# A change to a kernel

A Trainium2 kernel in Tile. Each change is traced through the code before it is run; then its result is given, and at the end why.

## The inputs

From the reference program:

~~~python
D_MODEL = 1024
BATCH = 1
SEQ = 512
DEPTH = 2
N_MIXERS = 2
BLOCK_Q = 128
EPS = 1e-6
FOX_HEADS = 16
FOX_HEAD_DIM = D_MODEL // FOX_HEADS
FOX_IN = 3 * D_MODEL + FOX_HEADS
FORGET_BIAS_INIT = 3.0
MLA_HEADS = 16
MLA_Q_RANK = 384
MLA_KV_RANK = 256
MLA_NOPE_DIM = 64
MLA_ROPE_DIM = 32
MLA_V_DIM = 64
MLA_QK_DIM = MLA_NOPE_DIM + MLA_ROPE_DIM
MLA_IN = MLA_Q_RANK + MLA_KV_RANK + MLA_ROPE_DIM
ROPE_THETA = 10000.0
N_GROUPS = 4
EXPERTS_PER_GROUP = 4
N_EXPERTS = N_GROUPS * EXPERTS_PER_GROUP
TOP_K_IN_GROUP = 2
D_EXPERT = 256
N_FOX_LAYERS = (DEPTH + 1) // 2
N_MLA_LAYERS = DEPTH // 2
DEPTH_2 = 1
CHUNK = 64
MIX_WIDTH = D_MODEL
CONV_WIDTH = MIX_WIDTH // 2
CONV_KSIZE = 31
RW_WIDTH = MIX_WIDTH - CONV_WIDTH
RW_HEAD_DIM = 64
RW_HEADS = RW_WIDTH // RW_HEAD_DIM
LORA_W = 64
LORA_A = 64
LORA_G = 128
RW_PROJ = 3 * RW_WIDTH + LORA_W + LORA_A + LORA_G
IN_PROJ = 2 * CONV_WIDTH + RW_PROJ
PEER_HEADS = 8
PEER_NKEYS = 128
PEER_TOPK = 16
PEER_QDIM = 256
LN_EPS = 1e-5
def setup_inputs(seed=0):
    out = dict(first_inputs(seed))
    for name, value in second_inputs(seed + 1).items():
        if name != "x":
            out[name + "_2"] = value
    return out
def setup_inputs(seed=0):
    import zlib
    import numpy as np
    out = dict(_drawn_inputs(seed))
    spreads = {}
    factors = {'b_ada': 3.082,
     'mix_norm': 7.409,
     'ffn_norm': 3.352,
     'fox_q_norm': 7.809,
     'fox_k_norm': 8.0,
     'mla_q_lat_norm': 8.0,
     'mla_kv_lat_norm': 8.0,
     'mla_q_norm': 8.0,
     'mla_k_norm': 8.0,
     'moe_b_grp': 8.0,
     'moe_b_rt': 8.0,
     'cond_b_2': 5.15,
     'conv_b_2': 8.0,
     'conv_ln_g_2': 55.103,
     'conv_ln_b_2': 200.0,
     'rw_w2_2': 38.852,
     'rw_a0_2': 8.0,
     'rw_kk_2': 61.047,
     'rw_ka_2': 35.507,
     'rw_rk_2': 4.498,
     'rw_lnx_g_2': 64.0,
     'rw_lnx_b_2': 200.0,
     'ln1_b_2': 2.804,
     'ln2_b_2': 2.781}
    for name, (base, spread) in spreads.items():
        noise = np.random.default_rng([zlib.crc32(name.encode()), seed]).standard_normal(out[name].shape)
        drawn = base * np.exp(spread * noise) if base else spread * noise
        out[name] = __import__('jax').numpy.asarray(drawn.astype(out[name].dtype))
    for name, factor in factors.items():
        out[name] = (out[name] * factor).astype(out[name].dtype)
    return out
~~~

## The kernel

This version passes the check below. Parts that the changes do not touch are left out, as marked.

~~~python
import contextlib
import functools
import itertools
import concourse.bass as bass
import concourse.tile as tile
from concourse import mybir
from concourse.masks import make_identity
F32 = mybir.dt.float32
F32R = mybir.dt.float32r
BF16 = mybir.dt.bfloat16
I32 = mybir.dt.int32
U32 = mybir.dt.uint32
AF = mybir.ActivationFunctionType
OP = mybir.AluOpType
# ... lines 15 to 17 left out
CAP = 104
KEPT = 4
T = 512
D = 1024
class Net:
    def __init__(self, nc, tc, ctx, A, out, dbg=None):
        self.nc, self.tc, self.ctx, self.A, self.out = nc, tc, ctx, A, out
        self.dbg = dbg or {}
        self.more, self.extra, self.turn, self.ND = None, {}, {}, 10
        self.holds, self.hold = [], None
        ec = ctx.enter_context
        self.cp = ec(tc.tile_pool(name="const", bufs=1))
        self.wp = ec(tc.tile_pool(name="wstream", bufs=1))
        self.xp = ec(tc.tile_pool(name="resid", bufs=1))
        self.sm = ec(tc.tile_pool(name="small", bufs=2))
        self.dram = ec(tc.tile_pool(name="dram", bufs=1, space=bass.MemoryType.DRAM))
        self.ps_acc = ec(tc.tile_pool(name="ps_acc", bufs=1, space=PSUM))
        self.ps = None
        self.consts()
    def psum(self, tag, bufs, shape=(128, 512), name=None):
        pool = self.ps_acc if tag == "acc" else self.ps
        return pool.tile(list(shape), F32, tag=tag, bufs=bufs, name=name or tag)
    def psum_pool(self, name):
        return self.tc.tile_pool(name=name, bufs=1, space=PSUM, reuse_waits="tile")
    def consts(self):
        nc, cp = self.nc, self.cp
        self.ident = cp.tile([128, 128], F32, name="ident")
# ... lines 45 to 55 left out
        self.before = cp.tile([128, 128], BF16, name="before")
        nc.gpsimd.affine_select(self.before, self.ones_b, pattern=[[1, 128]], base=0, channel_multiplier=-1,
                                compare_op=OP.is_gt, fill=0.0)
# ... lines 59 to 73 left out
    def wtile(self, tag, dt):
        k = self.turn[tag] = self.turn.get(tag, 0) + 1
        n = self.extra.get(tag, 0) if self.more else 0
        if n and k % (n + 4) >= 4:
            return self.more.tile([128, 1024], dt, tag=tag + "x", bufs=n, name=tag)
        return self.wp.tile([128, 1024], dt, tag=tag, bufs=4, name=tag)
    def raw(self, src):
        w = src.shape[-1]
        r = self.wtile("wraw", F32)
        self.nc.sync.dma_start(out=r[:, :w], in_=src)
        return r
    def weight(self, src, w=1024, eng=None):
        nc = self.nc
        eng = eng or nc.vector
        r = self.raw(src)
        hi = self.wtile("whi", F32R)
        lo = self.wtile("wlo", F32R)
        hold = self.holds.pop(0) if self.holds else self.hold
        with self.tc.issue_after(hold) if hold else contextlib.nullcontext():
            nc.scalar.activation(hi[:, :w], r[:, :w], AF.Copy)
        self.low = eng.tensor_tensor(lo[:, :w], r[:, :w], hi[:, :w].bitcast(F32), op=OP.subtract).ins
        return hi, lo
# ... lines 96 to 102 left out
    def rsqrt(self, x, n, name, bufs=2):
# ... lines 104 to 108 left out
        V = nc.vector
        V.tensor_scalar(t, x.bitcast(I32), 1, None, op0=OP.arith_shift_right)
        V.tensor_scalar(y.bitcast(I32), t, -1, 0x5F3759DF, op0=OP.mult, op1=OP.add)
        for _ in range(3):
# ... lines 113 to 130 left out
        for half in (1, 0):
# ... lines 132 to 149 left out
        ps = self.psum("misc", 1)
# ... lines 151 to 161 left out
        pt = self.psum("tr", 2)
# ... lines 163 to 170 left out
        for _ in range(n):
# ... lines 172 to 179 left out
        V = nc.vector
# ... lines 181 to 189 left out
        V = nc.vector
# ... lines 191 to 223 left out
    def modulate(self, x, r, a, sh, h, pool, bufs=3):
# ... lines 225 to 239 left out
    def rms_mod(self, x, gain, sc, sh, hp, pool, tiles=((0, 512),)):
# ... lines 241 to 252 left out
        ps = {}
# ... lines 254 to 294 left out
    def heads(self, quart, oT, pool, first=()):
        nc = self.nc
        ready, run, pt = [], [], []
        for k in range(1):
            pt.append([pool.tile([128, 13, 128], F32R, name=f"pt{k}{n}") for n in "hl"])
# ... lines 300 to 306 left out
        more = fill()
# ... lines 308 to 311 left out
        for _ in first:
# ... lines 313 to 326 left out
    def fox_cum(self, h, cq, ck, room, keep):
        nc, A = self.nc, self.A
# ... lines 329 to 348 left out
        pt = self.psum("tr", 2)
        for i in range(4):
            nc.tensor.transpose(pt[:, i * 16:(i + 1) * 16], xf[:, i * 128:(i + 1) * 128], self.ident[:16, :16])
        nc.vector.tensor_copy(lt, pt[:, :64].rearrange("p (a b) -> p a b", a=4))
        yield
# ... lines 354 to 361 left out
        for r in range(3):
            both = room[:16, r, :].bitcast(BF16)
# ... lines 364 to 368 left out
            if r < 2:
                nc.vector.tensor_tensor(t, t, part, op=OP.subtract)
    def fox_heads(self, h, oT, keep, pool):
        nc, A = self.nc, self.A
# ... lines 373 to 378 left out
        def quart(quart, ready):
            qk = []
            for which, g in ((0, gq), (1, gk)):
                ws = [self.weight(A["fox_w_in"][(4 * which + quart) * 2 + k]) for k in range(2)]
                raw = pool.tile([128, 4, 4, 64], F32, tag="qk_raw", bufs=4, name="qk_raw")
                ss = self.small([128, 4, 4], "qk_ss")
                for i in range(4):
                    ps = self.psum("acc", 2)[:, :256]
                    self.proj_tok(ps, h, ws, i)
# ... lines 388 to 390 left out
                    nc.vector.tensor_tensor(raw[:, i], ps.rearrange("p (a b) -> p a b", a=4),
                                            g[:, None, :].to_broadcast([128, 4, 64]), op=OP.mult)
                    yield
# ... lines 394 to 398 left out
                qk.append((raw, r))
            ws = [self.weight(A["fox_w_in"][(8 + quart) * 2 + k]) for k in range(2)]
            vh = pool.tile([128, 4, 256], F32R, tag="v_h", bufs=2, name="v_h")
            vl = pool.tile([128, 4, 256], F32R, tag="v_l", bufs=2, name="v_l")
            for i in range(4):
                ps = self.psum("acc", 2)[:, :256]
                self.proj_tok(ps, h, ws, i)
                nc.scalar.activation(vh[:, i, :], ps, AF.Copy)
                nc.vector.tensor_tensor(vl[:, i, :], ps, vh[:, i, :].bitcast(F32), op=OP.subtract)
                if i == 3:
                    ready += [functools.partial(prep, quart, hh, qk, vh, vl) for hh in range(4)]
                yield
        def prep(quart, hh, qk, vh, vl):
            st = []
            for which in range(2):
                raw, r = qk[which]
                two = pool.tile([128, 4, 2, 64], F32, tag="qk_two", bufs=3, name="qk_two")
                nc.gpsimd.tensor_tensor(two, raw[:, :, hh, None, :].to_broadcast([128, 4, 2, 64]),
                                        r[:, :, hh, None, None].to_broadcast([128, 4, 2, 64]), op=OP.mult)
                pt = self.psum("tr", 2)
                for i in range(4):
                    nc.tensor.transpose(pt[:, i * 128:(i + 1) * 128], two[:, i].rearrange("p a b -> p (a b)"), self.ident)
                a = pool.tile([128, 512], F32R, tag="qst" if which == 0 else "khh", bufs=2, name="st")
                nc.scalar.activation(a, pt, AF.Copy)
                st.append(a)
                if which == 0:
                    nc.vector.tensor_tensor(a[64:, :], pt[64:, :], a[64:, :].bitcast(F32), op=OP.subtract)
                else:
                    b = pool.tile([64, 512], F32R, tag="kl", bufs=2, name="kl")
                    nc.vector.tensor_tensor(b, pt[:64, :], a[:64, :].bitcast(F32), op=OP.subtract)
                    st.append(b)
            q, kk, kl = st
            def score(i, s, n):
                mm = nc.tensor.matmul
                e = slice(i * 128, (i + 1) * 128)
# ... lines 434 to 439 left out
            cs = slice(hh * 64, (hh + 1) * 64)
            return score, vh[:, :, cs], vl[:, :, cs]
        self.heads(quart, oT, pool, self.fox_cum(h, cq, ck, oT[:, 2:8], keep))
    def proj_tok(self, ps, h, ws, i):
        e = slice(i * 128, (i + 1) * 128)
# ... lines 445 to 447 left out
        for kd in range(nk):
            w = ws[kd // per]
            c = slice((kd % per) * n, (kd % per + 1) * n)
            self.mm3(ps, (h[0][:, kd, e], h[1][:, kd, e]), (w[0][:, c], w[1][:, c]), kd == 0, kd == nk - 1)
    def split(self, src, pool, tag):
# ... lines 453 to 456 left out
        for c in range(n):
            nc.scalar.activation(hi[:, c, :], src[:, c, :], AF.Copy)
            nc.vector.tensor_tensor(lo[:, c, :], src[:, c, :], hi[:, c, :].bitcast(F32), op=OP.subtract)
        return hi, lo
    def out_proj(self, x, oT, w, g1, pool, then=None):
        nc = self.nc
        o = self.split(oT, pool, "o")
        for c in range(8):
            wt = self.weight(w[c])
            ps = self.psum("acc", 2)
            for kd in range(8):
                e = slice(kd * 128, (kd + 1) * 128)
                self.mm3(ps, (wt[0][:, e], wt[1][:, e]), (o[0][:, kd, :], o[1][:, kd, :]), kd == 0, kd == 7)
            if then and c:
                then(c - 1)
            nc.vector.scalar_tensor_tensor(x[:, c, :], ps, g1[:, c:c + 1], x[:, c, :], op0=OP.mult, op1=OP.add)
        if then:
            then(7)
    def rope_tables(self, keep, pool):
        nc, A = self.nc, self.A
        V = nc.vector
# ... lines 478 to 487 left out
        for name, quarter in (("cos", 0.25), ("sin", 0.0)):
# ... lines 489 to 501 left out
            out.append(o)
        return out
    def rope(self, eng, x, cs, n, pool):
        c = cs[0][:, :, None, :].to_broadcast([128, 4, n, 16])
        s = cs[1][:, :, None, :].to_broadcast([128, 4, n, 16])
        x1, x2 = x[:, :, :, 0:16], x[:, :, :, 16:32]
        t = [pool.tile([128, 4, n, 16], F32, tag=f"rp{i}", bufs=1, name=f"rp{i}") for i in range(4)]
        eng.tensor_tensor(t[0], x1, c, op=OP.mult)
        eng.tensor_tensor(t[1], x2, s, op=OP.mult)
        eng.tensor_tensor(t[2], x1, s, op=OP.mult)
        eng.tensor_tensor(t[3], x2, c, op=OP.mult)
        eng.tensor_tensor(x1, t[0], t[1], op=OP.subtract)
        eng.tensor_tensor(x2, t[2], t[3], op=OP.add)
    def mla_load(self, ws, sh, shw, pool):
# ... lines 516 to 529 stand in the diff
                for kd in range(8):
                    b = [t[:, kd:kd + 1].to_broadcast([128, 128]) for t in sh]
                    c = slice((kd % 4) * 256, (kd % 4) * 256 + 256)
                    v = ws[k - 1 + kd // 4]
                    self.mm3(ps, b, (v[0][:, c], v[1][:, c]), kd == 0, kd == 7)
                nc.scalar.activation(shw[:, k // 2 * 256:k // 2 * 256 + 256], ps, AF.Copy)
                yield
    def mla_begin(self, stack, x, gain, mod):
        nc, A = self.nc, self.A
        V = nc.vector
        pool = stack.enter_context(self.pool("m_h", "right"))
# ... lines 541 to 543 left out
        V.tensor_tensor(sh[1], mod[:, 0:8], sh[0].bitcast(F32), op=OP.subtract)
        h = [pool.tile([128, 8, 512], F32R, name=n) for n in ("h_hi", "h_lo")]
        acc = self.keep.tile([128, 512], F32, tag="e_acc", bufs=1, name="m_acc")
        shw = pool.tile([128, 768], F32, name="m_shw")
        ws = []
        load = self.mla_load(ws, sh, shw, pool)
        self.begun = h, ws, acc, shw, load
        def then(c):
            nc.scalar.activation(h[0][:, c, :], x[:, c, :], AF.Copy, scale=a[:, c:c + 1])
            V.scalar_tensor_tensor(h[1][:, c, :], x[:, c, :], a[:, c:c + 1], h[0][:, c, :].bitcast(F32), op0=OP.mult,
                                   op1=OP.subtract)
            t = self.keep.tile([128, 512], F32, tag="e_sq", bufs=2, name="m_sq") if c else acc
# ... lines 556 to 562 stand in the diff
        h, ws, acc, shw, load = self.begun
        lat = room[:, 0:6, :].rearrange("p a b -> p (a b)").rearrange("p (a b) -> p a b", b=768)
        ss = pre.tile([128, 4, 4], F32, name="lat_ss")
        cuts = {0: [(0, 256, 0)], 1: [(0, 128, 1), (128, 256, 2)], 2: [(0, 128, 3)]}
# ... lines 567 to 574 stand in the diff
            return ps
        ps = project(0)
        for k, (g, i) in enumerate(rows):
            ahead = project(k + 1) if k < 11 else None
            if k == 0:
                rt = self.rms(x, None, acc)
            out = lat[:, i, g * 256:(g + 1) * 256]
            V.scalar_tensor_tensor(out, ps, rt[:, i:i + 1], shw[:, g * 256:(g + 1) * 256], op0=OP.mult, op1=OP.add)
            for a, b, col in cuts[g]:
                sq = room[:, 6 + k % 2, :]
# ... lines 585 to 598 left out
        for c in range(5):
            pt = self.psum("tr", 2)
            for i in range(4):
                nc.tensor.transpose(pt[:, i * 128:(i + 1) * 128], lat[:, i, c * 128:(c + 1) * 128], self.ident)
            nc.scalar.activation(lh[:, c, :], pt, AF.Copy, scale=gl[:, c:c + 1])
            V.scalar_tensor_tensor(ll[:, c, :], pt, gl[:, c:c + 1], lh[:, c, :].bitcast(F32), op0=OP.mult,
                                   op1=OP.subtract)
# ... lines 606 to 612 left out
        for i in range(4):
            sq = room[:, 6 + i % 2, :]
# ... lines 615 to 618 left out
    def mla_heads(self, lat, cs, oT, pool):
        nc, A = self.nc, self.A
        V = nc.vector
        cq, ckv, gq, gk, kss, kr = lat
        def quart(quart, ready):
            ws = [self.weight(A["mla_w_uq01"][quart], 768), self.weight(A["mla_w_uq2"][quart], 384)]
            rq = pool.tile([128, 4, 4, 96], F32, tag="qk_raw", bufs=4, name="rq")
            ss = self.small([128, 4, 4], "qk_ss")
            for i in range(4):
                ps = self.psum("acc", 2)[:, :384]
                self.proj_tok(ps, cq, ws, i)
# ... lines 630 to 634 left out
                yield
# ... lines 636 to 641 left out
            ws = [self.weight(A["mla_w_ukv"][quart])]
# ... lines 643 to 646 left out
            for i in range(4):
                ps = self.psum("acc", 2)
                self.proj_tok(ps, ckv, ws, i)
# ... lines 650 to 655 left out
                V.tensor_tensor(vl[:, i, :], ps[:, 256:], vh[:, i, :].bitcast(F32), op=OP.subtract)
                if i < 3:
                    yield
# ... lines 659 to 666 left out
            yield
        def prep(hh, rq, rk, vh, vl):
            st = []
            for src in (rq, rk):
                pt = self.psum("tr", 2)
                for i in range(4):
                    nc.tensor.transpose(pt[:96, i * 128:(i + 1) * 128], src[:, i, hh, :], self.ident)
                a = pool.tile([96, 512], F32R, tag="qh" if src is rq else "kh", bufs=2, name="st")
                b = pool.tile([96, 512], F32R, tag="ql" if src is rq else "kl", bufs=2, name="st")
                nc.scalar.activation(a, pt[:96, :], AF.Copy)
                V.tensor_tensor(b, pt[:96, :], a.bitcast(F32), op=OP.subtract)
                st.append((a, b))
            q, k = st
            def score(i, s, n):
                e = slice(i * 128, (i + 1) * 128)
# ... lines 682 to 684 left out
            c = slice(hh * 64, (hh + 1) * 64)
# ... lines 686 to 688 left out
        V = self.nc.vector
        m = pool.tile([128, n], F32, name=name + "_m")
        V.tensor_reduce(m, x, axis=AX.X, op=OP.max)
# ... lines 692 to 695 left out
        V.tensor_reduce(f, e, axis=AX.X, op=OP.max)
# ... lines 697 to 699 left out
        nc, A = self.nc, self.A
# ... lines 701 to 705 left out
    def moe_begin(self, stack, x, gain, mod, loads):
        nc = self.nc
        V = nc.vector
        wr, br = loads
        keep = self.keep = stack.enter_context(self.pool("e_l", "right"))
# ... lines 711 to 715 left out
        pt = self.psum("S", 2)
        lt = keep.tile([128, 512], F32, tag="e_row", bufs=1, name="lt")[:20]
        self.begun = acc, a, pt, br
        def then(c):
# ... lines 720 to 726 left out
            if c == 7:
                self.holds = [self.early] * 3
                nc.scalar.activation(lt, pl[:20, :], AF.Copy)
                for i in range(4):
                    nc.tensor.transpose(pt[:, i * 20:(i + 1) * 20], lt[:, i * 128:(i + 1) * 128], self.ident[:20, :20])
            if c == 0:
                ps = self.psum("tr", 2)
# ... lines 734 to 737 left out
        return then
    def moe_route(self, r, keep, pool):
        nc, A = self.nc, self.A
        V = nc.vector
        _, _, pt, br = self.begun
# ... lines 743 to 749 left out
        V.tensor_tensor(ge, gl, gm[:, :, None].to_broadcast([128, 4, 4]), op=OP.subtract)
        nc.scalar.activation(ge, ge, AF.Exp)
        gs = pool.tile([128, 4], F32, name="gs")
        V.tensor_reduce(gs, ge, axis=AX.X, op=OP.add)
# ... lines 754 to 759 left out
        V.scalar_tensor_tensor(ig, o1, NEG, ig, op0=OP.mult, op1=OP.add)
        m2, o2 = self.first_max(ig, 4, 4, pool, "e2")
        dm = pool.tile([128, 4], F32, name="dm")
        V.tensor_tensor(dm, m2, m1, op=OP.subtract)
        nc.scalar.activation(dm, dm, AF.Exp)
        den = pool.tile([128, 4], F32, name="den")
        V.scalar_tensor_tensor(den, dm, 1.0, gs, op0=OP.add, op1=OP.mult)
# ... lines 767 to 771 left out
        for k, o in enumerate((o1, o2)):
# ... lines 773 to 786 left out
        ent = keep.tile([128, 8, 16, 3], F32, name="ent")
        mf = mk.rearrange("p k a g j -> p (k a) (g j)")
        V.tensor_tensor(ent, mf[:, :, :, None].to_broadcast([128, 8, 16, 3]),
                        val.rearrange("p k a v -> p (k a) v")[:, :, None, :].to_broadcast([128, 8, 16, 3]), op=OP.mult)
        pos = keep.tile([128, 8], F32, name="pos")
# ... lines 792 to 794 left out
        V.tensor_reduce(pos, mf, axis=AX.X, op=OP.add)
        cnt = pool.tile([128, 1], F32, name="cnt")
        V.tensor_reduce(cnt, pp[:, 64:80], axis=AX.X, op=OP.max)
        ci = keep.tile([128, 1], I32, name="cnt_i")
        V.tensor_copy(ci, cnt)
        return ent, pos, ci
    def moe_list(self, ent, pos, b, keep, pool):
        nc = self.nc
        V = nc.vector
        io = pool.tile([128, CAP], F32, tag="l_io", name=f"io{b}")
        nc.gpsimd.iota(io, pattern=[[1, CAP]], base=CAP * b, channel_multiplier=0, allow_small_or_imprecise_dtypes=True)
        at = pool.tile([128, 8, CAP], F32, tag="l_at", name=f"at{b}")
        V.tensor_tensor(at, io[:, None, :].to_broadcast([128, 8, CAP]), pos[:, :, None].to_broadcast([128, 8, CAP]),
                        op=OP.is_equal)
        ps = self.psum("pv", 1)
        for k in range(8):
            nc.tensor.matmul(out=ps[:CAP, :48], lhsT=at[:, k, :], rhs=ent[:, k].rearrange("p a b -> p (a b)"),
# ... lines 812 to 821 left out
    def moe_rows(self, hf, pool, dram, name):
        nc = self.nc
        rows = dram.tile([T, D], F32, name=name)
        for i in range(4):
            r = pool.tile([128, D], F32, tag="h_row", bufs=4, name="h_row")
            for b in range(2):
                pt = self.psum("S" if b else "tr", 2)
                for c in range(4):
                    nc.tensor.transpose(pt[:, c * 128:(c + 1) * 128], hf[:, b * 4 + c, i * 128:(i + 1) * 128], self.ident)
# ... lines 831 to 834 left out
            nc.scalar.dma_start(out=rows[i * 128:(i + 1) * 128, :], in_=r)
        return rows
    def moe_block(self, l, e, lists, rows, y, pool, first=False, kept=None):
        nc, A = self.nc, self.A
        tok, row, wt = lists[0][:, 0, e:e + 1], lists[0][:, 1, e:e + 1], lists[1][:, e:e + 1]
        V = nc.vector
        idc = self.ident[:CAP, :CAP]
        hg = pool.tile([128, D], F32, tag="hg", bufs=2, name="hg")[:CAP]
        nc.gpsimd.indirect_dma_start(out=hg, out_offset=None, in_=rows[:, :],
                                     in_offset=bass.IndirectOffsetOnAxis(ap=tok, axis=0))
        yield
        gh = pool.tile([128, 8 * CAP], F32R, tag="gh", bufs=2, name="gh")
        gl = pool.tile([128, 8 * CAP], F32R, tag="gl", bufs=2, name="gl")
        for b in range(2):
            pt = self.psum("tr", 2)
            for c in range(4):
                nc.tensor.transpose(pt[:, c * CAP:(c + 1) * CAP], hg[:, (b * 4 + c) * 128:(b * 4 + c + 1) * 128], idc)
            f = slice(b * 4 * CAP, (b + 1) * 4 * CAP)
            nc.scalar.activation(gh[:, f], pt[:, :4 * CAP], AF.Copy)
            V.tensor_tensor(gl[:, f], pt[:, :4 * CAP], gh[:, f].bitcast(F32), op=OP.subtract)
        yield
        pa = self.psum("acc", 2)[:CAP]
        for k in range(4):
            if k == 2:
                yield
            w = self.weight(A["moe_w_gu"][l, e, k], eng=nc.gpsimd if k == 3 or (first and k < 3) else None)
            for j in range(2):
                c = slice((k * 2 + j) * CAP, (k * 2 + j + 1) * CAP)
                f = slice(j * 512, (j + 1) * 512)
# ... lines 864 to 868 left out
        yield
        pt = self.psum("tr", 2)
# ... lines 871 to 875 left out
        V.tensor_tensor(dl, pt[:, :2 * CAP], dh.bitcast(F32), op=OP.subtract)
        yield
        py = [self.psum("S", 2)[:CAP] for _ in range(2)]
        for k in range(2):
            w = self.weight(A["moe_w_dn"][l, e, k], eng=nc.gpsimd if k else None)
            c = slice(k * CAP, (k + 1) * CAP)
            for j in range(2):
                f = slice(j * 512, (j + 1) * 512)
                self.mm3(py[j], (dh[:, c], dl[:, c]), (w[0][:, f], w[1][:, f]), k == 0, k == 1)
        if kept is not None:
            yh, yl = (pool.tile([CAP, D], F32R, tag=n, bufs=2, name=n) for n in ("yk_h", "yk_l"))
            for j in range(2):
                f = slice(j * 512, (j + 1) * 512)
                nc.scalar.activation(yh[:, f], py[j], AF.Copy)
                V.tensor_tensor(yl[:, f], py[j], yh[:, f].bitcast(F32), op=OP.subtract)
            at = pool.tile([CAP, T], F32R, tag="yk_at", bufs=2, name="yk_at")
            V.tensor_scalar(at, self.tokens[:CAP], lists[2][:, e:e + 1], None, op0=OP.is_equal)
            kept.append((yh, yl, at))
            return
        ys = pool.tile([128, D], F32, tag="ys", bufs=2, name="ys")[:CAP]
        nc.scalar.activation(ys[:, :512], py[0], AF.Copy)
        V.tensor_copy(ys[:, 512:], py[1])
        nc.gpsimd.indirect_dma_start(out=y[:, :], out_offset=bass.IndirectOffsetOnAxis(ap=row, axis=0), in_=ys,
                                     in_offset=None, bounds_check=2 * T - 1, oob_is_err=False)
    def moe_blocks(self, *a, first=False, kept=None, late=None):
        run = [self.moe_block(a[0], e, *a[1:], first=first and e == 0,
                              kept=kept if kept is not None and e >= 16 - KEPT else None) for e in range(16)]
        side = []
        for e in range(-2, 17):
            for k in (0, -1, 1, 0, -1, 2):
                if 0 <= e + k < 16:
                    next(run[e + k], None)
                for g in side:
                    next(g, None)
            if late:
                side += late(e - 1)
        for g in side:
            for _ in g:
                pass
    def moe_add(self, kept, x, g, then=None):
        nc = self.nc
        for c in range(8):
            ps = self.psum("acc", 2)
            e = slice(c * 128, (c + 1) * 128)
            for k, (yh, yl, at) in enumerate(kept):
                nc.tensor.matmul(out=ps, lhsT=yh[:, e], rhs=at, start=k == 0, stop=False)
                nc.tensor.matmul(out=ps, lhsT=yl[:, e], rhs=at, start=False, stop=k == len(kept) - 1)
            if then and c:
                then(c - 1)
            nc.vector.scalar_tensor_tensor(x[:, c, :], ps, g[:, c:c + 1], x[:, c, :], op0=OP.mult, op1=OP.add)
            yield
        if then:
            then(7)
    def moe_zero(self, y, pool):
        nc = self.nc
# ... lines 931 to 963 stand in the diff
        nc = self.nc
        self.hold = None
        n = nc.values_load(cnt[0:1, 0:1], min_val=0, max_val=T)
        with self.tc.If(n > CAP * b):
            if b == 1:
                self.moe_zero(y, pool)
            lists = self.moe_list(ent, pos, b, pool, pool)
            self.moe_blocks(l, lists, rows, y, pool)
            self.moe_rest(l, b + 1, cnt, ent, pos, rows, y, pool, mix)
            if b == 1:
                for _ in mix():
                    pass
    def moe_layer(self, l, x, gain, mod, begin):
        nc = self.nc
        V = nc.vector
        dram = self.dram
        keep = self.keep
        g2 = mod[:, 40:48]
        self.extra = dict(wraw=10, whi=3, wlo=3)
        room = self.room = contextlib.ExitStack()
        self.more = room.enter_context(self.pool("e_w", "right"))
        for t in ("wraw", "whi", "wlo"):
            self.turn[t] = 3
        y = dram.tile([2 * T, D], F32, name=f"y{l}")
        with self.pool("e_h") as p:
            acc, a, _, _ = self.begun
            self.moe_zero(y, p)
            h = p.tile([128, 8, 512], F32, name="h_f")
            r = self.rms(x, None, acc)
            ent, pos, cnt = self.moe_route(r, keep, p)
            lists = self.moe_list(ent, pos, 0, keep, p)
            holds, self.holds = self.holds, []
            for k in range(2):
                e = slice(256 * k, 256 * k + 256)
                self.modulate(x[:, :, e], r[:, 2 * k:2 * k + 2], a, mod[:, 24:32], [h[:, :, e]], p)
            rows = self.moe_rows(h, p, dram, f"rows{l}")
            self.holds = holds
        with self.pool("e_blk") as p:
            self.tokens = keep.tile([128, T], F32, tag="e_row", bufs=1, name="tokens")
            nc.gpsimd.iota(self.tokens, pattern=[[1, T]], base=0, channel_multiplier=0,
# ... lines 1004 to 1014 stand in the diff
            for _ in self.moe_add(kept[2:4], x, g2, then):
                pass
    def pool(self, name, side=None):
        return self.tc.tile_pool(name=name, bufs=1, reuse_waits="tile", **({"side": side} if side else {}))
    def fox_layer(self, x, gain, mod, then):
        with self.pool("f_o") as po:
            oT = po.tile([128, 8, 512], F32, name="oT")
            with self.pool("f_h") as ph:
                with self.pool("f_pre") as pre:
                    h = self.rms_mod(x, gain, mod[:, 8:16], mod[:, 0:8], ph, pre)
                with self.pool("f_heads") as p:
                    self.fox_heads(h, oT, ph, p)
            with self.pool("f_out") as p:
                self.out_proj(x, oT, self.A["fox_w_out"], mod[:, 16:24], p, then=then())
    def mla_layer(self, x, mod, cs, stack, then):
        with self.pool("m_o") as po:
            oT = po.tile([128, 8, 512], F32, name="oT")
            with self.pool("m_lat") as pl:
                with stack, self.room, self.pool("m_pre2") as pre:
# ... lines 1034 to 1036 left out
            with self.pool("m_out") as p:
                self.out_proj(x, oT, self.A["mla_w_out"], mod[:, 16:24], p, then=then())
    def add_sums(self, sums, x, c, n):
        self.nc.tensor.matmul(out=sums, lhsT=self.ones.to_broadcast([128, 128]), rhs=x[:, c, :], start=c == 0, stop=c == n - 1)
    def center(self, x, n, out, pool, eps, sums=None):
        nc = self.nc
        V = nc.vector
        f = 128.0 * n
        if sums is None:
            sums = self.psum("acc", 2)
            for c in range(n):
                self.add_sums(sums, x, c, n)
        st = self.psum("acc", 2)
        for c in range(n):
            V.scalar_tensor_tensor(out[:, c, :], sums, -1.0 / f, x[:, c, :], op0=OP.mult, op1=OP.add)
# ... lines 1052 to 1056 left out
        pt = self.psum("misc", 1)
        for i in range(4):
            nc.tensor.transpose(pt[:, i:i + 1], row[:, i * 128:(i + 1) * 128], self.ident[:1, :1])
# ... lines 1060 to 1065 left out
    def adaln(self, x, sc, sh, xc, h, pool, sums=None):
# ... lines 1067 to 1070 left out
        rb = self.center(x, 8, xc, pool, 1e-5, sums)
# ... lines 1072 to 1080 left out
    def proj_feat(self, src, h, n=T, eng=None):
        w = self.weight(src, eng=eng)
        ps = self.psum("acc", 2)
        for kd in range(8):
            e = slice(kd * 128, (kd + 1) * 128)
# ... lines 1086 to 1094 left out
        nc.scalar.activation(out, ps, AF.Copy, scale=om)
        nc.vector.scalar_tensor_tensor(out[:, 1:], ps[:, :511], mu, out[:, 1:], op0=OP.mult, op1=OP.add)
    def head_rows(self, v, pool):
        nc = self.nc
        pt = self.psum("tr", 2)
        for i in range(4):
            nc.tensor.transpose(pt[:2, i * 128:(i + 1) * 128], v[:, 2 * i:2 * i + 2], self.ident)
        r = pool.tile([2, 512], F32, tag="hrow", bufs=2, name="hrow")
        nc.scalar.activation(r, pt[:2, :], AF.Copy)
        ps = self.psum("misc", 1)
        nc.tensor.matmul(out=ps, lhsT=self.sel2, rhs=r, start=True, stop=True)
        return ps
    def head_sums(self, sq, st):
        for i in range(4):
            self.nc.tensor.matmul(out=st[:, 2 * i:2 * i + 2], lhsT=sq[:, i * 128:(i + 1) * 128], rhs=self.half,
                                  start=True, stop=True)
    def second_consts(self, pool):
        nc = self.nc
        self.half = pool.tile([128, 2], F32, name="half")
        nc.vector.memset(self.half, 0.0)
        for j in range(2):
            nc.vector.memset(self.half[64 * j:64 * j + 64, j:j + 1], 1.0)
# ... lines 1117 to 1127 left out
        nc.vector.scalar_tensor_tensor(self.cent, self.block1, -1.0 / 64, self.ident, op0=OP.mult, op1=OP.add)
# ... lines 1129 to 1135 left out
        nc.vector.tensor_tensor(self.strict, self.incl, self.ident, op=OP.subtract)
        nc.vector.tensor_copy(self.mask3[:, 0:128], self.incl)
        nc.vector.tensor_copy(self.mask3[:, 256:384], self.incl)
    def conv_in(self, h, room, sg):
        nc = self.nc
        self.u = []
        for c in range(4):
            u = room[:, c * 542:(c + 1) * 542]
            nc.gpsimd.memset(u[:, :30], 0.0)
            pb = self.proj_feat(self.A["w_in2"][4 + c], h, eng=nc.gpsimd)
            nc.scalar.activation(sg, pb, AF.Sigmoid)
            pa = self.proj_feat(self.A["w_in2"][c], h, eng=nc.gpsimd)
            nc.vector.tensor_tensor(u[:, 30:], pa, sg, op=OP.mult)
            self.u.append(u)
            yield
    def conv_taps(self, acc, room, after):
        nc = self.nc
        V = nc.vector
        cw, cb = self.conv_w
        ND = self.ND
        for c in range(4):
            u = self.u[c]
            tap = lambda j: (u[:, j:j + 512], cw[:, c, j:j + 1])
            sums = room[:, 2168:2680]
            with self.tc.issue_after(after):
                V.tensor_scalar(acc[:, c, :], tap(0)[0], tap(0)[1], cb[:, c:c + 1], op0=OP.mult, op1=OP.add)
            nc.scalar.activation(sums, tap(30)[0], AF.Copy, scale=tap(30)[1])
            for j in range(ND, 30):
                t = room[:, 2680 + j % 2 * 512:3192 + j % 2 * 512]
                nc.scalar.activation(t, tap(j)[0], AF.Copy, scale=tap(j)[1])
                nc.gpsimd.tensor_tensor(sums, sums, t, op=OP.add)
# ... lines 1167 to 1169 left out
                yield
            V.tensor_tensor(acc[:, c, :], acc[:, c, :], sums, op=OP.add)
            yield
# ... lines 1173 to 1181 left out
    def rwkv_in(self, h, keep, fin, room, pool):
        nc, A = self.nc, self.A
        V = nc.vector
# ... lines 1185 to 1205 left out
        be = keep.tile([128, 4, 512], F32, name="be")
# ... lines 1207 to 1270 left out
        pt = self.psum("tr", 2)
# ... lines 1272 to 1276 left out
        V = nc.vector
# ... lines 1278 to 1281 left out
                nc.tensor.matmul(out=ps[:, g * 128:(g + 1) * 128], lhsT=s["be"][r0:r0 + 64, c, g * 128:(g + 1) * 128],
                                 rhs=s["ar"][r0:r0 + 64, c, g, 0, :], start=True, stop=True)
# ... lines 1284 to 1306 left out
    def rwkv_pair(self, s, xbd, vt, g, c, outs, pool):
        nc = self.nc
        V = nc.vector
        mm = nc.tensor.matmul
        wc, be, ka, ar = s["wc"][:, c, 4 * g:4 * g + 4], s["be"][:, c], s["ka"][:, c], s["ar"][:, c, g]
        ge = slice(g * 128, (g + 1) * 128)
        big = lambda name, shape, bufs=2: pool.tile([128] + shape, F32, tag=name, bufs=bufs, name=name)
        half = lambda j: slice(64 * j, 64 * j + 64)
        pt = self.psum("tr", 2)
# ... lines 1316 to 1376 left out
    def rwkv_scan(self, s, xbd, vt, y, pool):
        nc = self.nc
        V = nc.vector
# ... lines 1380 to 1382 left out
        rows = lambda hd: (slice((hd % 2) * 64, (hd % 2) * 64 + 64), hd // 2)
# ... lines 1384 to 1409 left out
    def rwkv_out(self, yr, s_sgd, bv, pool):
        nc = self.nc
        V = nc.vector
        lg = self.load_cols(pool, "rw_lnx_g")
        lb = self.load_cols(pool, "rw_lnx_b")
        g2 = self.load_cols(pool, "rw_g2")
# ... lines 1416 to 1431 left out
    def second_begin(self, x):
        sums = self.begun = self.psum("pv", 1)
        return iter(()), lambda c: self.add_sums(sums, x, c, 8)
    def second_mix(self, x, mod):
        nc = self.nc
        sums = self.begun
        V = nc.vector
# ... lines 1439 to 1482 left out
        V = self.nc.vector
        V.max(out=v[:, 0:8], in_=x)
        V.max_index(out=i[:, 0:8], in_max=v[:, 0:8], in_values=x)
        y = pool.tile([128, w], F32, tag=f"t16_{w}", bufs=2, name="t16")
        V.match_replace(out=y, in_to_replace=v[:, 0:8], in_values=x, imm_value=-3.0e38)
        V.max(out=v[:, 8:16], in_=y)
        V.max_index(out=i[:, 8:16], in_max=v[:, 8:16], in_values=y)
    CAND = ((0, 1, 16, 0), (1, 1, 8, 16), (2, 1, 5, 24), (3, 1, 4, 29), (4, 1, 3, 33), (5, 3, 2, 36), (8, 8, 1, 42))
    def peer_top(self, h, v1, i1, cv, ci, pool):
        nc, A = self.nc, self.A
        V = nc.vector
        for m in range(16):
            hd, half = m // 2, m % 2
# ... lines 1496 to 1518 left out
        V = nc.vector
# ... lines 1520 to 1529 left out
        V.tensor_reduce(mx, g, axis=AX.X, op=OP.add)
# ... lines 1531 to 1537 left out
        for r0, n, w, at in self.CAND:
# ... lines 1539 to 1590 left out
    def peer_gates(self, trip, gd, pool):
        nc = self.nc
        V = nc.vector
        io = pool.tile([128, 128], F32, name="io")
        nc.gpsimd.iota(io, pattern=[[1, 128]], base=0, channel_multiplier=0, allow_small_or_imprecise_dtypes=True)
        tr = trip.rearrange("p a b c -> p a (b c)")
        for blk in range(12):
            st = pool.tile([128, 128, 32], F32, tag="stage", bufs=2, name="stage")
            for oc in range(4):
                t0 = blk * 32 + oc * 8
                a1 = pool.tile([128, 8, 128], F32, tag="a1", bufs=2, name="a1")
                for t in range(8):
# ... lines 1603 to 1607 left out
                    else:
                        eng = V if t < 3 else nc.gpsimd
# ... lines 1610 to 1622 left out
    def peer_layer(self, x, mod):
        nc, A = self.nc, self.A
        V = nc.vector
# ... lines 1626 to 1629 left out
        with self.pool("p_keep") as keep:
# ... lines 1631 to 1656 left out
            with self.pool("p_run") as p, self.psum_pool("ps_y") as py:
# ... lines 1658 to 1678 left out
                def fetch(a):
# ... lines 1680 to 1693 left out
                    hl = p.tile([128, 384], F32R, tag="hid_l", bufs=2, name="hid_l")
# ... lines 1695 to 1710 left out
                for a in range(128):
                    hh, hl, w, low = nxt
# ... lines 1713 to 1730 left out
        V = nc.vector
# ... lines 1732 to 1754 left out
    def peer_out(self, y, y3, grow, xr, pool):
        nc, A = self.nc, self.A
        V = nc.vector
# ... lines 1758 to 1761 left out
        for tiles in ((3,), (0, 1, 2)):
# ... lines 1763 to 1765 left out
            rows = []
# ... lines 1767 to 1789 left out
        nc, A = self.nc, self.A
# ... lines 1791 to 1913 left out
~~~

## The check

Each version is built for the chip and then run in the instruction-level simulator with its race detector on. The run must end, and the outputs must be finite and agree with the reference within bounds. A version can fail by a data race, a semaphore race, a deadlock, NaN or inf, wrong values, a read of memory that it has not written, or a refusal by the build. The simulator fills memory that was never written with NaN and refuses most reads of bytes that still belong to an earlier tile. Tile gives a tile its slot at its first write; tiles of one tag take their slots in the order in which the code first writes them, while other ready work may be reordered; a deadlock over slots is found when the kernel is built.

## Change 1, to the kernel above

~~~diff
--- before.py
+++ after.py
@@ -516,14 +516,7 @@
         nc, A = self.nc, self.A
         V = nc.vector
         for k in range(6):
-            if k < 2:
-                r = self.raw(A["mla_w_in"][k])
-                w = [pool.tile([128, 1024], F32R, name=f"m_w{n}{k}") for n in "hl"]
-                nc.scalar.activation(w[0], r, AF.Copy)
-                V.tensor_tensor(w[1], r, w[0].bitcast(F32), op=OP.subtract)
-                ws.append(w)
-            else:
-                ws.append(self.weight(A["mla_w_in"][k], eng=nc.gpsimd if k % 2 else V))
+            ws.append(self.weight(A["mla_w_in"][k], eng=nc.gpsimd if k % 2 else V))
             yield
             if k % 2:
                 ps = self.psum("misc", 1)[:, :256]
@@ -556,7 +549,7 @@
             nc.scalar.activation(t, x[:, c, :], AF.Square)
             if c:
                 nc.gpsimd.tensor_tensor(acc, acc, t, op=OP.add)
-        return itertools.islice(load, 3), then
+        return itertools.islice(load, 2), then
     def mla(self, x, cs, room, pool, pre):
         nc, A = self.nc, self.A
         V = nc.vector
@@ -567,8 +560,8 @@
         rows = [(g, i) for g in range(3) for i in range(4)]
         def project(k):
             g, i = rows[k]
-            if i == 0 and g:
-                for _ in range(3):
+            if i == 0:
+                for _ in range(3 if g else 1):
                     next(load)
             ps = self.psum("acc", 2)[:, :256]
             self.proj_tok(ps, h, ws[2 * g:2 * g + 2], i)
@@ -931,33 +924,36 @@
         z = pool.tile([128, D], F32, tag="hg", bufs=2, name="y_zero")
         nc.gpsimd.memset(z, 0.0)
         nc.sync.dma_start(out=y.rearrange("(a p) d -> p a d", p=128), in_=z[:, None, :].to_broadcast([128, 8, D]))
-    def moe_mix(self, x, y, g, pool):
+    def moe_mix(self, x, y, g, pool, more=None):
         nc = self.nc
         V = nc.vector
         ab = []
         for i in range(4):
-            a = pool.tile([128, D], F32, tag="hg", bufs=2, name="y1")
-            b = pool.tile([128, D], F32, tag="ys", bufs=2, name="y2")
+            p, tags = (pool, ("hg", "ys")) if i < 2 or more is None else (more, ("y1", "y2"))
+            a, b = (p.tile([128, D], F32, tag=t, bufs=2, name=t) for t in tags)
             nc.sync.dma_start(out=a, in_=y[i * 128:(i + 1) * 128, :])
             nc.sync.dma_start(out=b, in_=y[T + i * 128:T + (i + 1) * 128, :])
             ab.append((a, b))
-            if i % 2 == 0:
-                continue
+            if more is None:
+                yield from self.moe_mix1(x, i, a, b, g)
+        if more is not None:
+            for i in range(4):
+                yield from self.moe_mix1(x, i, *ab[i], g)
+    def moe_mix1(self, x, i, a, b, g):
+        nc = self.nc
+        V = nc.vector
+        e = slice(i * 128, (i + 1) * 128)
+        V.tensor_tensor(a, a, b, op=OP.add)
+        for half in range(2):
+            pt = self.psum("tr", 2)
+            for j in range(4):
+                c = half * 4 + j
+                nc.tensor.transpose(pt[:, j * 128:(j + 1) * 128], a[:, c * 128:(c + 1) * 128], self.ident)
+            for j in range(4):
+                c = half * 4 + j
+                V.scalar_tensor_tensor(x[:, c, e], pt[:, j * 128:(j + 1) * 128], g[:, c:c + 1], x[:, c, e],
+                                       op0=OP.mult, op1=OP.add)
             yield
-            for i in (i - 1, i):
-                e = slice(i * 128, (i + 1) * 128)
-                a, b = ab[i]
-                nc.gpsimd.tensor_tensor(a, a, b, op=OP.add)
-                yield
-                for half in range(2):
-                    pt = self.psum("tr", 2)
-                    for j in range(4):
-                        c = half * 4 + j
-                        nc.tensor.transpose(pt[:, j * 128:(j + 1) * 128], a[:, c * 128:(c + 1) * 128], self.ident)
-                    for j in range(4):
-                        c = half * 4 + j
-                        V.scalar_tensor_tensor(x[:, c, e], pt[:, j * 128:(j + 1) * 128], g[:, c:c + 1], x[:, c, e],
-                                               op0=OP.mult, op1=OP.add)
     def moe_rest(self, l, b, cnt, ent, pos, rows, y, pool, mix):
         if CAP * b >= T:
             return
@@ -1004,11 +1000,13 @@
                            allow_small_or_imprecise_dtypes=True)
             kept = []
             mix = lambda: self.moe_mix(x, y, g2, p)
-            late = lambda e: [self.moe_add(kept[0:2], x, g2)] if e == 13 else [mix()] if e == 14 else []
+            late = lambda e: [self.moe_add(kept[0:2], x, g2)] if e == 13 else []
             self.moe_blocks(l, lists, rows, y, p, first=True, kept=kept, late=late)
             self.more = None
             room.close()
             side, then = begin(room)
+            for _ in self.moe_mix(x, y, g2, p, room.enter_context(self.pool("e_t", "right"))):
+                next(side, None)
             for _ in side:
                 pass
             self.moe_rest(l, 1, cnt, ent, pos, rows, y, p, mix)
~~~

### Trace

1. The diff, in order.
 - `mla_load`: for k = 0 and 1 the dedicated tiles `m_wh0`, `m_wl0`, `m_wh1`, `m_wl1` (four of 4 KiB per partition in `m_h`) go away. All six weights now come from `self.weight`, tags `whi` and `wlo`.
 - `mla_begin`: `islice(load, 3)` becomes `islice(load, 2)`.
 - `project`: at g = 0, i = 0 it now advances `load` once; other groups still advance it three times.
 - `moe_mix`: a `more` pool and tags `y1`, `y2`; loads are split from arithmetic, which moves to `moe_mix1`; the add of `a` and `b` moves from GpSimd to Vector.
 - `moe_layer`: the mix leaves `late` and runs after `begin(room)`, with a new pool `e_t` on the right, entered on `room`.

2. Generator positions. The trips of `mla_load` yield thus: k=0 yields 1; k=1 yields 2 after the weight and 3 after the `misc` matmuls; k=2 yields 4; k=3 yields 5 and 6; k=4 yields 7; k=5 yields 8 and 9.
 The slice of 2 stops with `ws` of length 2 and no shift product. `project(0)` then calls `next(load)` once, which runs the `misc` matmuls over `ws[0]`, `ws[1]` and writes `shw[:, 0:256]`. `project(4)` takes yields 4, 5, 6 and `project(8)` takes 7, 8, 9. No `next` passes the ninth yield, so no StopIteration.

3. Is `shw` written before its first read? The read is `shw[:, g * 256:(g + 1) * 256]` in the loop body at k = 0, after `project(0)` and `project(1)`. The write at k//2 = 0 covers columns 0 to 255 and is emitted inside `project(0)`. Groups 1 and 2 get columns 256 to 767 from `project(4)` and `project(8)`, emitted at loop k = 3 and 7, before their reads at 4 and 8. The question closes on `for _ in range(3 if g else 1)`.

4. Consumption of `side`. `for _ in self.moe_mix(...): next(side, None)` yields twice per i, eight times in all. The first two calls load weights 0 and 1; the rest return None. An islice that is exhausted does not pull a third item from `load`, so the position in step 2 holds. For the second program `side` is `iter(())`, and `next` with a default is harmless.

5. Do weights 0 and 1 survive until used? `self.more = None` stands before `begin(room)`, so `wtile` has n = 0 and takes `wp` slots, four per tag. `ws[0]` and `ws[1]` hold two of the `whi` and two of the `wlo` slots from the mix until `project(0..3)` in `mla`. Between lies `moe_rest` with its `If` blocks, whose `moe_blocks` asks for 16 × 6 = 96 weights per level.
 Can those starve? Inside a block each weight is followed at once by its own users: `w = self.weight(A["moe_w_gu"]...)` and then the j loop, or `moe_w_dn` followed by `self.mm3(py[j], ...)`. The user of one weight is emitted before the next weight. With slots drawn from those free, two remaining slots suffice; a third weight waits only for matmuls already emitted. No wait inside the `If` has to reach the projections after it. A strict ring that insisted on the slot of `ws[0]` would stall, but allocation is from a free pool. This closes with that remaining exposure.

6. Later weights in `mla`. At `project(4)` the row projections 0 to 3 over `ws[0:2]` are already emitted, so weights 2 and 3 take the two other slots. At `project(8)` rows 4 to 7 over `ws[2:4]` are emitted and the first pair is dead. Four slots carry the six weights without a cycle.

7. Operand legality of the new weights. k = 0 uses Vector and k = 1 GpSimd for the `lo` subtraction; all operands are SBUF. The Trainium skill's PSUM page bars GpSimd only from PSUM. Width is 1024 by default, so `c` up to 1024 and the `proj_tok` slices are filled. The ScalarE copy now sits under `issue_after(hold)` if `self.hold` is set; any such instruction was traced earlier, so the edge points backwards. Where `hold` is assigned is left out.

8. `moe_mix` with `more`. i = 0, 1 take `hg` and `ys` in `p`, two slots each; i = 2, 3 take `y1` and `y2` in `e_t`, two slots each. All eight tiles are live at once and eight slots exist, so no load waits for arithmetic emitted after it. Older `hg` and `ys` users belong to finished expert generators. Shapes are 128 × 1024, fully written by `y[i*128:...]` and `y[T + i*128:...]`.
 With `more=None`, inside the `If`, each i loads and then runs `moe_mix1` before the next; two slots suffice. Each `ab[i]` pairs with its own i, so columns of `x` match.

9. Is `y` complete when read? Experts 12 to 15 go to `kept` and do not scatter. Experts 0 to 11 scatter inside `moe_blocks`, which finishes before the mix is emitted. Loads of the DRAM tile therefore follow both `moe_zero` and the scatters in traced order, and Tile adds the waits. In the overflow path `moe_zero(y)` comes after the mix loads, a tracked write after read.

10. Updates to `x`. `moe_add(kept[0:2])`, the mix and `moe_add(kept[2:4], x, g2, then)` are all additions on Vector; `then` still runs last, so the MLA input sees every contribution exactly once. Mixing was removed from `late` and added once, so there is no double count.

11. `moe_mix1` engines. `V.tensor_tensor(a, a, b)` takes two SBUF inputs starting at partition 0, the same quadrant, so the hang described for Vector on different quadrants does not apply. The transposes write 4 × 128 columns of one `tr` bank, and Vector reads one PSUM input per instruction. PSUM tags do not grow. The shift product in `misc` is copied out by ScalarE before `rms` is traced.

12. Space. `e_t` is 2 tags × 2 slots × 4096 = 16384 bytes per partition; the removed `m_w` tiles are 4 × 4096 = 16384. While `m_h` is open the right side is unchanged. For the second program `e_w` (16 × 4096 bytes) has closed before `e_t` opens, so its peak is not raised inside `moe_layer`.

13. Pool order. `room.close()` precedes `begin(room)`; an ExitStack can be entered again. After the first MoE, `with stack, self.room` closes `room` first (`e_t`, then `m_h`), then `stack`: last in, first out. After the second MoE `begin` leads to `second_begin`, which opens no pool, but `e_t` stays on `room`. Where that `room` is closed lies in left-out lines; if `e_l` closed below an open `e_t`, the build could object. The printed lines do not show this.

14. Weighing. No printed line gives a race, stale read or wrong index. The riskiest new access is the read of `ws[0]` and `ws[1]` after the `If`; it closes on the `mm3` calls that directly follow each weight in `moe_block`, leaving two slots enough. The residual risks are the unseen close of `e_t` (build refusal) and slots held across the `If` (deadlock). The forecast is a pass, with moderate confidence.

Verdict before the run: it passes the check (chance of passing: 66 in 100).

### Result

The version deadlocked.

~~~text
DeadlockException: Deadlock detected!
Tile whi_6673 (needed by I-6622, BassTileConditionalBlock from kernel.py::963) is waiting for a slot of tag 'whi' (without tag= or offset=, a tile's tag is its name) of pool 'wstream' (bufs=4); only 2 of that tag's slots are held (by whi_6532, whi_6547), but this control-flow block can't start until as many are free as its body uses.
If the tiles on a line above must be live at the same time, raise bufs= for their tag or give some of them another tag.
  line 1907, in kernel: with tile.TileContext(nc) as tc:
~~~

## Trying a fix

Steps 5 and 14 named slots held across the `If` as exposure, but not this rule. The message wants as many free `whi` slots (of `bufs=4`) as the block's body uses before it starts, while 2 are held by `whi_6532` and `whi_6547`. These are very likely the highs of weights 0 and 1: `islice(load, 2)` now draws them through `self.weight` before `moe_rest`, and `project`, after it, reads them. The body's weights take all four slots, so the block waits for readers that come behind it. The line that replaced the `m_w` tiles set this off; `wlo` has the same slip. This repair keeps both pairs outside `wstream` without new space. The four slots of `y1` and `y2` in `e_t` fit, are dead after the mix, and live on `room` with `m_h`.

~~~diff
--- before.py
+++ after.py
@@ -517,5 +517,12 @@
         V = nc.vector
         for k in range(6):
-            ws.append(self.weight(A["mla_w_in"][k], eng=nc.gpsimd if k % 2 else V))
+            if k < 2:
+                r = self.raw(A["mla_w_in"][k])
+                w = [self.spare.tile([128, 1024], F32R, tag=t, bufs=2, name=f"m_w{t}{k}") for t in ("y1", "y2")]
+                nc.scalar.activation(w[0], r, AF.Copy)
+                (nc.gpsimd if k else V).tensor_tensor(w[1], r, w[0].bitcast(F32), op=OP.subtract)
+                ws.append(w)
+            else:
+                ws.append(self.weight(A["mla_w_in"][k], eng=nc.gpsimd if k % 2 else V))
             yield
             if k % 2:
@@ -1005,6 +1012,7 @@
             self.more = None
             room.close()
+            self.spare = room.enter_context(self.pool("e_t", "right"))
             side, then = begin(room)
-            for _ in self.moe_mix(x, y, g2, p, room.enter_context(self.pool("e_t", "right"))):
+            for _ in self.moe_mix(x, y, g2, p, self.spare):
                 next(side, None)
             for _ in side:
@@ -1013,4 +1021,6 @@
             for _ in self.moe_add(kept[2:4], x, g2, then):
                 pass
+            if l:
+                room.close()
     def pool(self, name, side=None):
         return self.tc.tile_pool(name=name, bufs=1, reuse_waits="tile", **({"side": side} if side else {}))
~~~

No `wstream` tile then stays live across the `If`. The mix writes both `y1` and both `y2` tiles before the first `next(side)`, so the weights wait only for mix work that does not need them. Right-side space stays that of step 12. The added close for the second MoE meets step 13's exposure; it assumes `l` is 0 then 1 and that `second_begin` needs no pool. Left-out closes and another block-entry demand are the remaining risks; a pass is likelier than not. Chance of passing: 77 in 100.

The patched version passed the check.

The pass confirms that the block can start once weights 0 and 1 leave `wstream`; the patched version was not run on a chip. The patch cures the fault for the check. It gives up drawing the high and low tiles of these two weights from the shared stream, though `self.raw` still takes its `wraw` slots there, and their copies now wait for mix tiles. `if l: room.close()` rests on a guess at left-out lines, and no run tested it alone.

## Why change 1 failed

The message gives the rule that decides the case: a control-flow block cannot start until as many slots of a tag are free as its whole body uses. Slots are not lent to the body one tile at a time. Before the change, the dedicated `m_w{n}{k}` tiles of `m_h` carried weights 0 and 1 across `moe_rest`, so these weights held no slot of `wstream`.

On a chip. The build stops while the instructions are being ordered, so no program exists and nothing reaches a chip.

The trace in hindsight. Step 5 reached the right place, two slots held across `moe_rest`, and closed it wrongly: "two remaining slots suffice; a third weight waits only for matmuls already emitted". It counted slots as in straight-line code. That the `If` is admitted as a unit should have prompted a count for the body as a whole: it cycles 96 weights per level through a tag of four, while two slots stay held for the projections. The removed branch `if k < 2` pointed the same way, since it kept exactly the weights that live across the block out of the shared tag. The "remaining exposure" named in step 5 was a strict ring. Step 14 named the deadlock over slots held across the `If` as a residual risk, but repeated that two slots are enough.

As to step 13's worry about `e_t` on `room`: the patched version enters `e_t` before `begin(room)` and adds a close for it, and it passed with both.

To carry over. When a change moves tiles that live across a Tile `If` into a tag that the block's body also uses, count the slots held at entry against what the whole body uses, since the block is admitted as a unit and does not borrow the leftover slots tile by tile.
